# A change to a kernel

A Trainium2 kernel in raw Bass. Each change is traced through the code before it is run; then its result is given, and at the end why.

## The inputs

From the reference program:

~~~python
D_MODEL = 2048
BATCH = 1
SEQ = 256
DEPTH = 1
N_MEM = 256
MLA_HEADS = 16
QK_NOPE_DIM = 128
QK_ROPE_DIM = 64
V_HEAD_DIM = 128
KV_LORA_RANK = 512
QK_HEAD_DIM = QK_NOPE_DIM + QK_ROPE_DIM
SOFTMAX_SCALE = QK_HEAD_DIM ** -0.5
ROPE_THETA = 10000.0
Q_BLOCK = 128
LRU_WIDTH = D_MODEL
LRU_BLOCKS = 16
LRU_BLOCK_DIM = LRU_WIDTH // LRU_BLOCKS
LRU_CONV_WIDTH = 4
LRU_C = 8.0
X_HEADS = 4
X_HEAD_DIM = 128
D_FF = 5632
FFN_CONV_WIDTH = 3
EPS = 1e-6
Q_COLS = MLA_HEADS * QK_HEAD_DIM
IN_SIZES = (Q_COLS, KV_LORA_RANK, QK_ROPE_DIM, LRU_WIDTH, LRU_WIDTH, D_MODEL, D_MODEL)
IN_COLS = sum(IN_SIZES)
IN_SPLIT_IDX = tuple(int(v) for v in np.cumsum(IN_SIZES)[:-1])
kernel_name = "hybrid_mla_rglru_gated_merge_layer"
~~~

The reference program's inputs, by name, type and shape:

~~~text
x: float32 [1, 256, 2048]
mem: float32 [1, 256, 2048]
positions: int32 [1, 256]
g_pre_mix: float32 [1, 2048]
g_post_mix: float32 [1, 2048]
w_in: float32 [1, 2048, 11840]
g_ckv: float32 [1, 512]
w_ukv: float32 [1, 512, 4096]
w_o_mla: float32 [1, 2048, 2048]
w_conv_lru: float32 [1, 4, 2048]
b_conv_lru: float32 [1, 2048]
w_rg: float32 [1, 16, 128, 128]
b_rg: float32 [1, 16, 128]
w_ig: float32 [1, 16, 128, 128]
b_ig: float32 [1, 16, 128]
lru_lambda: float32 [1, 2048]
w_o_lru: float32 [1, 2048, 2048]
w_out: float32 [1, 2048, 2048]
g_pre_x: float32 [1, 2048]
g_post_x: float32 [1, 2048]
g_mem: float32 [1, 2048]
w_cq: float32 [1, 2048, 512]
w_ck: float32 [1, 2048, 512]
w_cv: float32 [1, 2048, 512]
w_co: float32 [1, 512, 2048]
g_pre_ffn: float32 [1, 2048]
g_post_ffn: float32 [1, 2048]
w_up: float32 [1, 2048, 11264]
w_fconv: float32 [1, 3, 11264]
b_fconv: float32 [1, 11264]
w_down: float32 [1, 5632, 2048]
~~~

## The kernel

This version passes the check below. Parts that the changes do not touch are left out, as marked.

~~~python
from contextlib import ExitStack
import concourse.bass as bass
from concourse import mybir
F32 = mybir.dt.float32
F32R = mybir.dt.float32r
I32 = mybir.dt.int32
ALU = mybir.AluOpType
ACT = mybir.ActivationFunctionType
AX = mybir.AxisListType.X
P = 128
D = 2048
T = 256
KT = D // P
HEADS, NOPE, ROPE = 16, 128, 64
QH = NOPE + ROPE
RANK = 512
RT = RANK // P
# ... lines 18 to 24 left out
OFF_CKV = HEADS * QH
OFF_LX = OFF_CKV + RANK + ROPE
# ... lines 27 to 40 left out
G_PRE_MIX, G_POST_MIX, G_PRE_X, G_POST_X, G_MEM, G_PRE_FFN, G_POST_FFN, B_CONV = range(0, 128, 16)
W_CONV, B_RG, B_IG, LAM, G_CKV = 128, 192, 208, 224, 240
# ... lines 43 to 61 left out
    def t(self, i, j):
        return i * self.tiles + self.t0 + j
# ... lines 64 to 67 left out
class Tally:
    def __init__(self, eng, sem):
        self.eng, self.sem, self.n, self.off = eng, sem, 0, 0
    def mark(self, ins):
        ins.then_inc(self.sem, 1)
        self.n += 1
        return ins
    def now(self):
        return self.off + self.n
    def wait(self):
        self.eng.wait_ge(self.sem, self.now())
    def link(self, ins):
        self.mark(ins)
        self.wait()
PH_A = Phase(None, 1, [0] * 7 + [5])
PH_Q0 = Phase(PH_A, 1, [0, 0, 0, 3])
PH_UKV = Phase(PH_Q0, 2, [4] * 4)
PH_Q = Phase(PH_UKV, HEADS // 2 - 1, [0, 0, 0, 3])
# ... lines 86 to 100 left out
def build(nc, a, out):
    def w3(ap):
        return ap.rearrange("(k p) c -> p k c", p=P)
    w_in, w_ukv, w_om, w_ol, w_out = (w3(a[n][0]) for n in ("w_in", "w_ukv", "w_o_mla", "w_o_lru", "w_out"))
# ... lines 105 to 111 left out
    with ExitStack() as ctx:
        def sb(name, shape, dt=F32):
            return ctx.enter_context(nc.sbuf_tensor(name, shape, dt))
        def sem(name):
            return ctx.enter_context(nc.semaphore(name))
        raw = sb("raw", [P, SLOTS, 2048])
        wsp = sb("wsp", [P, SLOTS, 2, 2048], F32R)
        hsp = sb("hsp", [P, KT, 2 * T], F32R)
        asp = sb("asp", [P, KT, 2 * T], F32R)
        big_a = sb("big_a", [P, KT, T])
        big_b = sb("big_b", [P, KT, T])
        scr = sb("scr", [P, 4096])
        cr = sb("cr", [P, 4, T])
# ... lines 125 to 131 stand in the diff
        cur = sb("cur", [P, 512])
        st = sb("st", [P, 96])
        nst = sb("nst", [P, 4, 20])
        ps = ctx.enter_context(nc.psum_tensor("ps", [P, 8, 512], F32))
        def s(c, n=1):
            return scr[:, c * T:(c + n) * T]
        a_tok = big_a[:, :, :].rearrange("p (m k) t -> p m (k t)", m=2)
        b_tok = big_b[:, :, :].rearrange("p (m k) t -> p m (k t)", m=2)
        out_sb = raw[:, 0:2, :]
        x3_tok, y_tok = a_tok, b_tok
# ... lines 142 to 147 stand in the diff
        SQ = [s(10 + j) for j in range(4)]
        PR = [scr[:, 384 * e:384 * e + 384] for e in range(2)]
        PT = [scr[:, 2048 + 384 * e:2048 + 384 * e + 384] for e in range(2)]
        QRAW, QROPE, ROTT = s(11), s(12), s(13)
        QN = [s(14), s(15)]
        VC = scr[:, 768:1280].rearrange("p (m e d) -> p m e d", m=2, e=2)
        KC = [cur[:, e * T:(e + 1) * T] for e in range(2)]
        GW = cur[:, :].rearrange("p (g e j) -> p g e j", g=2, e=2)
        XR, XC, RG, IG = ([s(n), s(n + 1)] for n in (0, 2, 4, 6))
# ... lines 157 to 166 left out
        UR, UC = [s(0), s(1), s(4), s(5)], [s(2), s(3), s(6), s(7)]
        HID = [s(12), s(13)]
        landed = [sem(f"landed{n}") for n in range(SLOTS)]
        hi_done, lo_done, gemm_step = sem("hi_done"), sem("lo_done"), sem("gemm_step")
        cross_done, tile_out = sem("cross_done"), sem("tile_out")
        dve_self, pool_self = sem("dve_self"), sem("pool_self")
        x_in = [sem(f"x_in{n}") for n in range(8)]
        par_in, pos_in, gate_w_in, mem_in, x2_in = (
            sem(n) for n in ("par_in", "pos_in", "gate_w_in", "mem_in", "x2_in"))
# ... lines 176 to 181 stand in the diff
            sem(n) for n in ("ckv_sq", "ckv_sum", "ckv_norm", "ckv_hi", "ckv_lo"))
        var_ready, root_ready = sem("var_ready"), sem("root_ready")
        angle_ready, table_ready = sem("angle_ready"), sem("table_ready")
        rot_done, roped = sem("rot_done"), sem("roped")
        scores_done, neg_max, exps_done, sums_inv, probs_ready, probs_turned, probs_copied, pv_done, o_hi, o_lo = (
            sem(n) for n in ("scores_done", "neg_max", "exps_done", "sums_inv", "probs_ready", "probs_turned",
                             "probs_copied", "pv_done", "o_hi", "o_lo"))
        gate_done = sem("gate_done")
        conv_done, gates_mm, gates_act, lru_t, lru_root, lru_a, lru_scan, y_act, hrg, hrg_hi, hrg_lo = (
            sem(n) for n in ("conv_done", "gates_mm", "gates_act", "lru_t", "lru_root", "lru_a", "lru_scan",
                             "y_act", "hrg", "hrg_hi", "hrg_lo"))
        lru_rc = sem("lru_rc")
        olg_sig, merged_out, m_hi, m_lo = sem("olg_sig"), sem("merged_out"), sem("m_hi"), sem("m_lo")
        mem_sq, mem_scaled, mem_turned, mem_hi, mem_lo = (
            sem(n) for n in ("mem_sq", "mem_scaled", "mem_turned", "mem_hi", "mem_lo"))
        rms_ready = sem("rms_ready")
        g_mix_in, wo_mm, wo_sq, wo_gain = (sem(n) for n in ("g_mix_in", "wo_mm", "wo_sq", "wo_gain"))
        x2_out, x2_sq, x2_scale, x2_turned, x2_hi, x2_lo = (
            sem(n) for n in ("x2_out", "x2_sq", "x2_scale", "x2_turned", "x2_hi", "x2_lo"))
        g_x_in, co_mm, co_sq, co_gain, diag_made = (sem(n) for n in ("g_x_in", "co_mm", "co_sq", "co_gain", "diag_made"))
        x3_turned, x3_hi, x3_lo, x3_out, x3_sq, rr_mm = (
            sem(n) for n in ("x3_turned", "x3_hi", "x3_lo", "x3_out", "x3_sq", "rr_mm"))
        up_ready, up_bias, up_conv, gelu_done, hid_out, hid_hi, hid_lo = (
            sem(n) for n in ("up_ready", "up_bias", "up_conv", "gelu_done", "hid_out", "hid_hi", "hid_lo"))
        dn_done, y_out, g_in = sem("dn_done"), sem("y_out"), sem("g_in")
        fin_sq, fin_out = sem("fin_sq"), sem("fin_out")
# ... lines 208 to 224 left out
        def load_rows(eng, rows):
            eng.wait_ge(prow_zero, 1)
            for tile, at, name in rows:
                src = a[name]
                if name == "w_fconv":
                    for kk in range(3):
                        eng.dma_start(PROW[0:2 * FT, tile + kk, :], src[0, kk].rearrange("(r c) -> r c", c=P)).then_inc(par_in, 16)
                    continue
                if name == "w_conv_lru":
                    src = src[0].rearrange("k (r c) -> (k r) c", c=P)
                elif name in ("b_rg", "b_ig"):
                    src = src[0]
                else:
                    src = src[0].rearrange("(r c) -> r c", c=P)
                n = src.shape[0]
                eng.dma_start(PROW[at:at + n, tile, :], src).then_inc(par_in, 16)
        def xst(h, n):
            at = 64 + 8 * h + 2 * n
# ... lines 243 to 264 left out
        def _(sp):
            def piece(ph, i, c, k, cols, src):
                if not isinstance(i, int) or ph.p(i, c) >= SLOTS:
                    sp.wait_ge(lo_done, ph.p(i, c) - SLOTS + 1)
                slot = (ph.p0 + c) % SLOTS
                dst = raw[:, slot, 0:k * cols].rearrange("p (k c) -> p k c", k=k)
                sp.dma_start(dst, src).then_inc(landed[slot], 16)
# ... lines 272 to 274 left out
            def plain(ph, w, base=0):
                def body(i):
                    for c in range(4):
                        wide(ph, i, c, w, i * 512 + base + (c // 2) * T)
                rounds(sp, ph, body)
            def q_cols(ph, unit0):
                def body(i):
                    for c in range(4):
# ... lines 283 to 294 stand in the diff
                    piece(PH_UKV, i, c, RT, 512, w_ukv[:, :, bass.ds(i * 2048 + c * 512, 512)])
            rounds(sp, PH_UKV, ukv)
            q_cols(PH_Q, 1)
            plain(PH_GM, w_in, OFF_GM)
            plain(PH_OM, w_om)
            def lru(i):
                for c in range(4):
                    wide(PH_LRU, i, c, w_in, i * T + (OFF_LX if c < 2 else OFF_LY))
# ... lines 303 to 327 left out
            sp.wait_ge(lo_done, PIECES)
            sp.dma_start(g_row, a["g_post_ffn"].to_broadcast([P, D])).then_inc(g_in, 16)
            for m in range(2):
                for b in range(4):
                    sp.wait_ge(fin_out, 4 * m + b + 1)
                    cols = slice(b * 512, (b + 1) * 512)
                    sp.dma_start(out_tok[:, m, cols], out_sb[:, m, cols]).then_inc(out_stored, 16)
            sp.wait_ge(out_stored, 128)
        @block.tensor
        def _(pe):
            last_in = {}
            def enter(ph, banks):
                need = max([last_in[b] + 1 for n, b in enumerate(banks)
                            if b in last_in and last_in[b] > ph.t0 + n - len(banks)] or [0])
                if need:
                    pe.wait_ge(tile_out, need)
                for n, b in enumerate(banks):
                    last_in[b] = ph.t_end - len(banks) + n
            def claim(ph, i, j, back=4):
                if not isinstance(i, int) or ph.t(i, j) >= back:
                    pe.wait_ge(tile_out, ph.t(i, j) + 1 - back)
# ... lines 349 to 388 left out
            def wide_unit(ph, i, u, src, between=None, ready=None):
                for c in (2 * u, 2 * u + 1):
                    wide_piece(ph, i, c, src, ready, paced=ready is not None)
                    if between:
                        between(c)
            def plain(ph, src):
                enter(ph, [0, 1, 2, 3])
                def body(i):
# ... lines 397 to 411 stand in the diff
                mm.then_inc(done, 1)
            def turn_x(ks):
                for k in ks:
                    if k % 4 == 0:
# ... lines 416 to 422 stand in the diff
                slot = c % SLOTS
                wv = [wsp[:, slot, part, 0:2 * (RANK + ROPE)].rearrange("p (k c) -> p k c", k=2) for part in range(2)]
                pe.wait_ge(x_lo, 2 * c + 2)
                for j in range(5):
                    for k in range(2):
                        def lhs(part, _, k=k, j=j):
                            at = min(j * P, RANK + ROPE - P)
                            return wv[part][:, k, at:at + P]
                        f, l = c == 0 and k == 0, c == 7 and k == 1
# ... lines 432 to 437 stand in the diff
                    if c == 0:
                        claim(ph, i, n, 3)
                    def lhs(part, k):
                        w = wsp[:, c % SLOTS, part, 0:8 * QH].rearrange("p (k c) -> p k c", k=4)
                        return w[:, k, j * P:(j + 1) * P]
                    feature_tile(ph, i, c, n, j, c % SLOTS, lhs, 4 * c, 4, hsp, c == 0, c == 3, c == 3 or n == 2)
# ... lines 444 to 453 stand in the diff
            q_piece(PH_Q0, 0, 0)
            ckv_stats()
            for c in range(1, 4):
                q_piece(PH_Q0, 0, c)
            def ukv(i):
                for c in range(4):
                    arrive(PH_UKV, i, c)
                    wv = [wsp[:, c, part, :].rearrange("p (k e c) -> p k e c", k=RT, e=2) for part in range(2)]
# ... lines 462 to 465 left out
                    both = wsp[:, c, :, :].rearrange("p h (k e c) -> p h k e c", k=RT, e=2)
                    for m in range(2):
                        claim(PH_UKV, i, 4 * c + 2 + m)
                        def rhs(k, two):
                            return both[:, :, k, :, P:2 * P] if two else wv[0][:, k, :, P:2 * P]
                        token_tile(PH_UKV, 2 + m, m, rhs, 0, RT, asp, True, True, True)
            pe.wait_ge(ckv_lo, RT)
            enter(PH_UKV, [0, 1, 2, 3])
# ... lines 474 to 495 stand in the diff
                    for b in range(3):
                        mm = pe.transpose(ps[:, 5 + 2 * e, b * P:(b + 1) * P], PR[e][:, b * P:(b + 1) * P], ident[:, :])
                    mm.then_inc(probs_turned, 1)
# ... lines 499 to 506 left out
            pe.wait_ge(tile_out, PH_UKV.t_end)
# ... lines 508 to 517 left out
            pe.wait_ge(o_lo, HEADS // 2)
# ... lines 519 to 536 left out
            def o_lru(i):
                wide_unit(PH_OL, i, 0, hsp)
                pe.wait_ge(hrg_lo, KT)
# ... lines 540 to 551 left out
            for p in range(16):
# ... lines 553 to 555 left out
                if p == 8:
                    pe.wait_ge(mem_lo, KT)
                for k in (2 * (p % 8), 2 * (p % 8) + 1):
                    for m in range(2):
                        if p == 0 and k == 0:
                            pe.wait_ge(tile_out, PH_OL.t_end - 2 + 2 * m)
                        for b in range(2):
                            at = (k % 2) * 1024 + b * 512
# ... lines 564 to 661 left out
            for n, ((f0, fn), up, dn) in enumerate(zip(GROUPS, PH_UP, PH_DN)):
# ... lines 663 to 665 left out
                def up_round(i, first=False, second=False):
                    def x3_ready(k):
                        pe.wait_ge(x3_lo, KT + k + 1)
# ... lines 669 to 675 left out
                    if first:
                        pe.wait_ge(x3_lo, 2 * KT)
# ... lines 678 to 689 left out
                for k in range(fn - 4):
# ... lines 691 to 693 left out
                    for m in (1, 0):
                        if k == 0 and m == 0:
                            pe.wait_ge(tile_out, up.t_end)
# ... lines 697 to 715 left out
                    for b in range(4):
                        for c, k in enumerate(last_ks):
                            mm = dn_mm(c, k, 1, b, False, c == 3)
                        mm.then_inc(dn_done, 1)
# ... lines 720 to 727 stand in the diff
            def hi(ph, i, c):
                p0 = ph.p0 + c
                if isinstance(i, int) and ph.p(i, c) >= PIECES:
                    return
                if c >= SLOTS and c - SLOTS < ph.n:
                    act.wait_ge(gemm_step, ph.g(i, ph.used[c - SLOTS]))
                elif not isinstance(i, int) or ph.g(i, 0) > 0:
# ... lines 735 to 737 left out
                act.activation(wsp[:, p0 % SLOTS, 0, 0:n], raw[:, p0 % SLOTS, 0:n], ACT.Copy).then_inc(hi_done, 1)
            def cross(ph, i, j, slot=None, bank=None, scaled=None):
# ... lines 740 to 742 left out
                if not isinstance(i, int) or ph.t(i, j) >= 3:
                    act.wait_ge(tile_out, ph.t(i, j) - 2)
                if scaled is not None:
                    act.wait_ge(up_ready, scaled)
                act.activation(cr[:, slot, :], ps[:, bank, T:2 * T], ACT.Copy).then_inc(cross_done, 1)
# ... lines 748 to 755 left out
            act.wait_ge(consts_made, 1)
# ... lines 757 to 765 left out
            def x_high(ks):
                for k in ks:
                    act.wait_ge(x_turned, k - k % 2 + 2)
                    act.activation(hsp[:, k, 0:T], ps[:, 5 + k // 2 % 3, (k % 2) * T:(k % 2 + 1) * T], ACT.Copy,
                                   scale=par[:, G_PRE_MIX + k:G_PRE_MIX + k + 1]).then_inc(x_hi, 1)
            x_high(range(6))
            for c in range(8):
# ... lines 773 to 781 stand in the diff
                act.wait_ge(tile_out, j + 1)
# ... lines 783 to 792 stand in the diff
                               scale=par[:, G_CKV + j:G_CKV + j + 1]).then_inc(ckv_hi, 1)
            hi(PH_Q0, 0, 4)
            hi(PH_Q0, 0, 5)
            for n, b in enumerate(Q_ORDER):
                cross(PH_Q0, 0, n, slot=n, bank=b)
            def ukv(i):
                for c in range(4):
                    hi(PH_UKV, i, c + LEAD)
                    for j in range(4):
# ... lines 802 to 807 stand in the diff
                    act.wait_ge(neg_max, u * 2 + e + 1)
                    for q in range(2):
                        n = 2 * e + q
                        blk = PR[e][:, P * q:P * q + P * (q + 1)]
                        act.activation(blk, blk, ACT.Exp, bias=st[:, 12 + n:13 + n],
                                       accum_out=st[:, 16 + n:17 + n]).then_inc(exps_done, 1)
                between(0)
                hi(ph, i, 4)
                for e in range(2):
                    act.wait_ge(probs_turned, u * 2 + e + 1)
                    act.activation(PT[e], ps[:, 5 + 2 * e, 0:384], ACT.Copy).then_inc(probs_copied, 1)
# ... lines 819 to 821 left out
                act.activation(asp[:, bass.ds(u * 2, 2), 0:T], ps[:, 6, :].rearrange("p (e t) -> p e t", e=2),
                               ACT.Copy).then_inc(o_hi, 1)
# ... lines 824 to 828 left out
            def gm_tiles(i, part):
                for e in range(2):
                    cross(PH_GM, i, 2 * part + e)
                for e in range(2):
                    act.wait_ge(tile_out, PH_GM.t(i, 2 * part + e + 1))
# ... lines 834 to 846 left out
            for m in range(2):
                act.activation(scr[:, 2048:4096], b_tok[:, m, :], ACT.Square, accum_out=st[:, m:m + 1]).then_inc(mem_sq, 1)
# ... lines 849 to 851 left out
            def y_gelu(i):
                for e in range(2):
                    act.wait_ge(tile_out, PH_LRU.t(i, 0) + 3 + e)
                    act.activation(YY[e], YY[e], ACT.Gelu_apprx_tanh).then_inc(y_act, 1)
            def y_hi(i):
                for e in range(2):
                    act.wait_ge(hrg, i * 2 + e + 1)
                    act.activation(asp[:, bass.ds(i * 2 + e, 1), 0:T].rearrange("p a t -> p (a t)"), YY[e],
                                   ACT.Copy).then_inc(hrg_hi, 1)
            def lru(i):
# ... lines 862 to 871 left out
                for e in range(2):
                    act.wait_ge(gates_mm, i * 2 + e + 1)
                    for g, (buf, b) in enumerate(((RG, B_RG), (IG, B_IG))):
                        act.activation(buf[e], ps[:, 4 + e, g * T:(g + 1) * T], ACT.Sigmoid,
                                       bias=par[:, bass.ds(i * 2 + b + e, 1)]).then_inc(gates_act, 1)
                for e in range(2):
                    act.wait_ge(gates_act, i * 4 + 2 * e + 2)
                    act.activation(TH[e], RG[e], ACT.Tanh, scale=par[:, bass.ds(i * 2 + LAM + e, 1)]).then_inc(lru_t, 1)
# ... lines 880 to 913 left out
            def mem_high(ks):
                for k in ks:
                    act.wait_ge(mem_turned, k - k % 2 + 2)
                    act.activation(asp[:, k, 0:T], ps[:, 4 + (k // 2) % 4, (k % 2) * T:(k % 2 + 1) * T], ACT.Copy,
                                   scale=par[:, G_MEM + k:G_MEM + k + 1]).then_inc(mem_hi, 1)
# ... lines 919 to 940 left out
            def x2_high(ks):
                for k in ks:
                    act.wait_ge(x2_turned, k - k % 2 + 2)
                    act.activation(hsp[:, k, 0:T], ps[:, 4 + (k // 2) % 4, (k % 2) * T:(k % 2 + 1) * T], ACT.Copy,
                                   scale=par[:, G_PRE_X + k:G_PRE_X + k + 1]).then_inc(x2_hi, 1)
# ... lines 946 to 1004 left out
            def x3_high(m, groups):
                for n in groups:
                    bank, k0, kn = X3_BANKS[m][n]
                    act.wait_ge(x3_turned, 4 * m + n + 1)
                    for k in range(k0, k0 + kn):
                        act.activation(asp[:, k, m * P:(m + 1) * P], ps[:, bank, (k - k0) * P:(k - k0 + 1) * P], ACT.Copy,
                                       scale=par[:, G_PRE_FFN + k:G_PRE_FFN + k + 1]).then_inc(x3_hi, 1)
# ... lines 1012 to 1024 left out
            for n, ((f0, fn), up, dn) in enumerate(zip(GROUPS, PH_UP, PH_DN)):
                def up_round(i, first=False, split=False):
# ... lines 1027 to 1062 left out
                    for e in range(2):
                        act.wait_ge(hid_out, i * 2 + f0 + e + 1)
                        act.activation(hsp[:, bass.ds(i * 2 + e, 1), 0:T].rearrange("p a t -> p (a t)"), HID[e],
                                       ACT.Copy).then_inc(hid_hi, 1)
# ... lines 1067 to 1078 left out
            for m in range(2):
                for b in range(4):
                    act.wait_ge(y_out, 8 * (len(GROUPS) - 1) + 4 * m + b + 1)
                    act.activation(sq_junk[:, b * 512:(b + 1) * 512], y_tok[:, m, b * 512:(b + 1) * 512], ACT.Square,
                                   accum_out=st[:, 40 + 4 * m + b:41 + 4 * m + b]).then_inc(fin_sq, 1)
                root(9 + m, st[:, 4 + m:5 + m], st[:, 2 + m:3 + m])
        @block.vector
        def _(dve):
            own = Tally(dve, dve_self)
            def lo(ph, i, c):
                p0 = ph.p0 + c
                if isinstance(i, int) and ph.p(i, c) >= PIECES:
                    return
                dve.wait_ge(hi_done, ph.p(i, c) + 1)
                n, slot = piece_size(ph, c), p0 % SLOTS
                dve.tensor_tensor(wsp[:, slot, 1, 0:n], raw[:, slot, 0:n], wsp[:, slot, 0, 0:n].bitcast(F32),
                                  ALU.subtract).then_inc(lo_done, 1)
# ... lines 1096 to 1102 left out
            def small_rms(n, src_sem, count):
                dve.wait_ge(src_sem, count)
                dve.tensor_scalar(st[:, 2:4], st[:, 0:2], 1.0 / D, EPS, ALU.mult, ALU.add).then_inc(var_ready, 1)
                dve.wait_ge(root_ready, n)
                newton(st[:, 2:4], st[:, 4:6], st[:, 6:8], st[:, 26:28])
            def newton(v, root_, r0, r):
# ... lines 1109 to 1112 left out
                ins = dve.tensor_tensor(r, r, r0, ALU.mult)
                ins.then_inc(rms_ready, 1)
                rms_n[0] += 1
                dve.wait_ge(rms_ready, rms_n[0])
            rms_n = [0]
            def rms(n, sum_sem, count, bank, width):
                dve.wait_ge(sum_sem, count)
# ... lines 1120 to 1132 stand in the diff
                own.link(dve.tensor_reduce(v, nst[:, norm, 0:8].rearrange("p (m b) -> p m b", m=2)[:, ms, :], AX, ALU.add))
                dve.tensor_scalar(v, v, 1.0 / D, EPS, ALU.mult, ALU.add).then_inc(var_ready, 1)
# ... lines 1135 to 1140 stand in the diff
                    dve.tensor_scalar(x, x, nst[:, 3, 14 + m:15 + m], None, ALU.mult).then_inc(x_scaled, 1)
            def x_low(ks):
                for k in ks:
                    dve.wait_ge(x_hi, k - k % 2 + 2)
                    dve.scalar_tensor_tensor(out=hsp[:, k, T:2 * T], in0=ps[:, 5 + k // 2 % 3, (k % 2) * T:(k % 2 + 1) * T],
# ... lines 1146 to 1174 stand in the diff
                    own.link(dve.tensor_scalar(SIN, COS, 1.0 / (2 * PI), MAGIC, ALU.mult, ALU.add))
                    own.link(dve.tensor_scalar(SIN, SIN, -MAGIC, None, ALU.add))
                    for part in TWO_PI:
                        own.link(dve.scalar_tensor_tensor(out=COS, in0=SIN, scalar=-part, in1=COS, op0=ALU.mult, op1=ALU.add))
                    own.link(dve.tensor_scalar(SIN, COS, 3.1415925, -3.1415925, ALU.min, ALU.max))
                    own.link(dve.scalar_tensor_tensor(out=COS, in0=SIN, scalar=-1.0, in1=SIN, op0=ALU.mult, op1=ALU.max))
                    dve.tensor_scalar(COS, COS, -1.0, PI / 2, ALU.mult, ALU.add).then_inc(angle_ready, 2)
            for j in range(RT):
                add(PH_A, 0, j, CKV[j], slot=(j + 3) % 4, bank=j).then_inc(tile_out, 1)
            dve.wait_ge(cross_done, 5)
# ... lines 1185 to 1198 stand in the diff
            dve.wait_ge(tile_out, 5)
            rotate(1, KR, KRAW)
            for j in range(RT):
                dve.wait_ge(ckv_hi, j + 1)
                dve.scalar_tensor_tensor(out=asp[:, j, T:2 * T], in0=CKV[j], scalar=par[:, G_CKV + j:G_CKV + j + 1],
# ... lines 1204 to 1209 stand in the diff
                         2: [(low, QN[1], high), (high, QRAW, high)]}
                for n, b in enumerate(Q_ORDER):
                    dve.wait_ge(cross_done, ph.t(i, n) + 1)
                    if b == 0:
                        ins = dve.tensor_tensor(QN[0], ps[:, b, 0:T], cr[:, n, :], ALU.add)
                    else:
                        for src, dst, to in moves[b]:
                            ins = dve.tensor_tensor(dst[to, :], ps[src, b, 0:T], cr[src, n, :], ALU.add)
                    ins.then_inc(tile_out, 1)
            q_out(PH_Q0, 0)
            def ukv(i):
                for c in range(4):
                    lo(PH_UKV, i, c + LEAD)
                    for j in range(2):
                        add(PH_UKV, i, 4 * c + j, tile_at(big_a, i * 8 + 2 * c + j)).then_inc(tile_out, 1)
                    for m in range(2):
                        add(PH_UKV, i, 4 * c + 2 + m, b_tok[:, m, bass.ds(i * 1024 + c * T, T)]).then_inc(tile_out, 1)
# ... lines 1227 to 1235 stand in the diff
                    own.link(dve.scalar_tensor_tensor(out=PR[e], in0=ps[:, 3 + e, 0:384], scalar=SCALE, in1=mask[:, :],
                                                      op0=ALU.mult, op1=ALU.add))
                    own.mark(dve.tensor_reduce(st[:, 8 + 2 * e:9 + 2 * e], PR[e][:, 0:P], AX, ALU.max))
                    own.link(dve.tensor_reduce(st[:, 9 + 2 * e:10 + 2 * e], PR[e][:, P:3 * P], AX, ALU.max))
                    dve.tensor_scalar(st[:, 12 + 2 * e:14 + 2 * e], st[:, 8 + 2 * e:10 + 2 * e], -1.0, None,
                                      ALU.mult).then_inc(neg_max, 1)
                for e in range(2):
                    dve.wait_ge(exps_done, u * 4 + 2 * e + 2)
                    dve.reciprocal(st[:, 20 + 2 * e:22 + 2 * e], st[:, 16 + 2 * e:18 + 2 * e]).then_inc(sums_inv, 1)
# ... lines 1245 to 1249 left out
                dve.tensor_tensor(asp[:, bass.ds(u * 2, 2), T:2 * T], ps[:, 6, :].rearrange("p (e t) -> p e t", e=2),
                                  asp[:, bass.ds(u * 2, 2), 0:T].bitcast(F32), ALU.subtract).then_inc(o_lo, 1)
# ... lines 1252 to 1256 left out
            def gm_tiles(i, part):
                for e in range(2):
                    add(PH_GM, i, 2 * part + e, tile_at(big_a, i * 4 + 2 * part + e)).then_inc(tile_out, 1)
# ... lines 1260 to 1266 left out
            for m in range(2):
                dve.tensor_scalar(b_tok[:, m, :], b_tok[:, m, :], st[:, 26 + m:27 + m], None, ALU.mult).then_inc(mem_scaled, 1)
            dve.wait_ge(gate_done, KT)
            n0 = own.n
            def om(i):
                own.n, own.off = n0, i * 4
                for c in range(4):
                    lo(PH_OM, i, c + LEAD)
                    if c % 2:
                        for e in range(2):
                            own.mark(add(PH_OM, i, c - 1 + e, cr[:, c - 1 + e, :]))
                        for e in range(2):
                            dve.wait_ge(dve_self, own.now() - 1 + e)
                            g = tile_at(big_a, i * 4 + c - 1 + e)
                            dve.tensor_tensor(g, g, cr[:, c - 1 + e, :], ALU.mult).then_inc(tile_out, 1)
# ... lines 1282 to 1284 left out
            def lru(i):
# ... lines 1286 to 1289 left out
                for e in range(2):
                    add(ph, i, e, XR[e]).then_inc(tile_out, 1)
                for e in range(2):
                    dve.wait_ge(tile_out, ph.t(i, e) + 1)
                    own.mark(dve.tensor_scalar(XC[e], XR[e], par[:, bass.ds(i * 2 + W_CONV + 48 + e, 1)],
                                               par[:, bass.ds(i * 2 + B_CONV + e, 1)], ALU.mult, ALU.add))
                for d in (1, 2, 3):
                    for e in range(2):
                        dve.wait_ge(dve_self, own.now() - 1 + (e if d == 3 else 0))
                        ins = dve.scalar_tensor_tensor(out=XC[e][:, d:T], in0=XR[e][:, 0:T - d],
                                                       scalar=par[:, bass.ds(i * 2 + W_CONV + 16 * (3 - d) + e, 1)],
                                                       in1=XC[e][:, d:T], op0=ALU.mult, op1=ALU.add)
                        if d == 3:
                            ins.then_inc(conv_done, 1)
# ... lines 1304 to 1445 left out
            def x3_low(m, groups):
                for n in groups:
                    bank, k0, kn = X3_BANKS[m][n]
# ... lines 1449 to 1470 left out
            for n, ((f0, fn), up, dn) in enumerate(zip(GROUPS, PH_UP, PH_DN)):
                n0 = own.n
                def up_round(i, first=False, split=False):
# ... lines 1474 to 1476 left out
                    def unit(v):
# ... lines 1478 to 1480 left out
                        for e in range(2):
                            m = i * 2 + f0 + e + v * FT
                            dve.wait_ge(up_bias, i * 4 + 2 * f0 + 2 * v + e + 1)
                            buf, src = UC[2 * v + e], UR[2 * v + e]
                            own.mark(dve.scalar_tensor_tensor(out=buf[:, 1:T], in0=src[:, 0:T - 1], scalar=col(W_F + P, m),
                                                              in1=buf[:, 1:T], op0=ALU.mult, op1=ALU.add))
                        for e in range(2):
                            m = i * 2 + f0 + e + v * FT
                            dve.wait_ge(dve_self, own.now() - 1 + e)
                            buf, src = UC[2 * v + e], UR[2 * v + e]
# ... lines 1491 to 1526 left out
                base = [own.n]
# ... lines 1528 to 1535 left out
                def dn_y(m, b):
# ... lines 1537 to 1540 left out
                    y, src = y_tok[:, m, b * 512:(b + 1) * 512], ps[:, 4 * m + b, :]
                    if n == 0:
                        dve.tensor_copy(y, src).then_inc(y_out, 1)
                    else:
                        dve.tensor_tensor(y, y, src, ALU.add).then_inc(y_out, 1)
# ... lines 1546 to 1561 left out
            def fin_rms(m):
# ... lines 1563 to 1565 left out
                dve.tensor_scalar(v, st[:, 48 + m:49 + m], 1.0 / D, EPS, ALU.mult, ALU.add).then_inc(var_ready, 1)
# ... lines 1567 to 1584 left out
            fin_rms(1)
            own.wait()
            for b in range(4):
                fin(1, b)
# ... lines 1589 to 1606 stand in the diff
                                         channel_multiplier=1)
                ins.then_inc(mask_made, 1)
            def attention(u):
                if not isinstance(u, int):
                    pool.wait_ge(pv_done, u)
                pool.tensor_copy(cur[:, :].rearrange("p (e t) -> p e t", e=2), big_a[:, bass.ds(u * 2, 2), :]).then_inc(kv_cur, 1)
                pool.tensor_copy(scr[:, 768:1280].rearrange("p (m d) -> p m d", m=2), b_tok[:, :, bass.ds(u * T, T)]).then_inc(kv_cur, 1)
# ... lines 1614 to 1620 left out
            pool.wait_ge(tile_out, PH_UKV.t_end)
# ... lines 1622 to 1647 left out
            def o_lru(i):
                own.n, own.off = n1, i * 2
                for e in range(2):
                    pool.wait_ge(olg_sig, i * 2 + e + 1)
                    pool.wait_ge(tile_out, PH_OL.t(i, 2 + e) + 1)
# ... lines 1653 to 1667 left out
NAMES = ["x", "mem", "positions", "g_pre_mix", "g_post_mix", "w_in", "g_ckv", "w_ukv", "w_o_mla", "w_conv_lru",
         "b_conv_lru", "w_rg", "b_rg", "w_ig", "b_ig", "lru_lambda", "w_o_lru", "w_out", "g_pre_x", "g_post_x",
         "g_mem", "w_cq", "w_ck", "w_cv", "w_co", "g_pre_ffn", "g_post_ffn", "w_up", "w_fconv", "b_fconv", "w_down"]
def kernel(**inputs):
    import numpy as np
    import concourse.bacc as bacc
    from concourse.bass_utils import run_bass_kernel_spmd
# ... lines 1675 to 1681 stand in the diff
    build(nc, aps, out)
    r = run_bass_kernel_spmd(nc, [{f"in_{name}": v for name, v in arrays.items()}], core_ids=[0])
    return r.results[0]["out"]
~~~

## The check

Each version is built for the chip and then run in the instruction-level simulator with its race detector on. The run must end, and the outputs must be finite and agree with the reference within bounds. A version can fail by a data race, a semaphore race, a deadlock, NaN or inf, wrong values, a read of memory that it has not written, or a refusal by the build. The simulator fills memory that was never written with NaN and refuses most reads of bytes that still belong to an earlier tile.

## Change 1, to the kernel above

~~~diff
--- before.py
+++ after.py
@@ -125,7 +125,6 @@
         par = sb("par", [P, 6 * P])
         ident = sb("ident", [P, P])
         ones = sb("ones", [P, P])
-        rotm = sb("rotm", [P, P])
         mask = sb("mask", [P, 3 * P])
         pos_i = sb("pos_i", [P, T], I32)
         invf = sb("invf", [P, 1])
@@ -142,6 +141,7 @@
         g_row, sq_junk = raw[:, 2, :], raw[:, 3, :]
         yg = scr[:, :].rearrange("p (m d) -> p m d", m=2)
         PROW = scr[:, 0:6 * P].rearrange("p (t c) -> p t c", c=P)
+        GROW = scr[:, 6 * P:7 * P]
         CKV = [s(j) for j in range(RT)]
         KRAW, KR, COS, SIN = s(4), s(5), s(6), s(7)
         RV, RS = s(8), s(9)
@@ -176,6 +176,7 @@
         out_stored = sem("out_stored")
         consts_made, prow_zero, mask_made = sem("consts_made"), sem("prow_zero"), sem("mask_made")
         lam_exp, kv_cur = sem("lam_exp"), sem("kv_cur")
+        g_in0, g_turned, g_ready = sem("g_in0"), sem("g_turned"), sem("g_ready")
         par_turned, par_ready = sem("par_turned"), sem("par_ready")
         x_sq, x_scaled, x_turned, x_hi, x_lo = (sem(n) for n in ("x_sq", "x_scaled", "x_turned", "x_hi", "x_lo"))
         ckv_sq, ckv_sum, ckv_norm, ckv_hi, ckv_lo = (
@@ -283,12 +284,19 @@
                         piece(ph, i, c, 4, 2 * QH, w_in[:, 4 * c:4 * c + 4, bass.ds(i * (2 * QH) + unit0 * 2 * QH, 2 * QH)])
                 rounds(sp, ph, body)
             load_x(sp, 0)
-            load_rows(sp, [(2, 0, "w_fconv"), (5, 0, "b_fconv"), (0, G_PRE_MIX, "g_pre_mix"), (0, G_PRE_X, "g_pre_x"),
-                           (0, G_MEM, "g_mem"), (0, G_PRE_FFN, "g_pre_ffn")])
+            sp.wait_ge(prow_zero, 1)
+            sp.dma_start(GROW[0:KT, :], a["g_pre_mix"][0].rearrange("(r c) -> r c", c=P)).then_inc(g_in0, 16)
+            def first_cols(c):
+                piece(PH_A, 0, c, 2, RANK + ROPE, w_in[:, 2 * c:2 * c + 2, OFF_CKV:OFF_LX])
+            first_cols(0)
+            first_cols(1)
+            load_rows(sp, [(0, G_PRE_X, "g_pre_x"), (0, G_MEM, "g_mem"), (0, G_PRE_FFN, "g_pre_ffn"), (0, B_CONV, "b_conv_lru"),
+                           (1, 0, "w_conv_lru"), (1, B_RG - P, "b_rg"), (1, B_IG - P, "b_ig"), (1, LAM - P, "lru_lambda"),
+                           (1, G_CKV - P, "g_ckv"), (2, 0, "w_fconv"), (5, 0, "b_fconv")])
             sp.dma_start(pos_i[:, :], a["positions"].to_broadcast([P, T])).then_inc(pos_in, 16)
             sp.dma_start(invf[:, :], a["inv_freq"]).then_inc(pos_in, 16)
-            for c in range(8):
-                piece(PH_A, 0, c, 2, RANK + ROPE, w_in[:, 2 * c:2 * c + 2, OFF_CKV:OFF_LX])
+            for c in range(2, 8):
+                first_cols(c)
             q_cols(PH_Q0, 0)
             def ukv(i):
                 for c in range(4):
@@ -397,15 +405,13 @@
                     for u in range(2):
                         wide_unit(ph, i, u, src)
                 rounds(pe, ph, body)
-            pe.wait_ge(consts_made, 4)
+            pe.wait_ge(consts_made, 2)
             def warm(count):
                 for _ in range(count):
                     pe.transpose(ps[:, 7, 0:P], ident[:, :], ident[:, :])
-            warm(28)
-            pe.wait_ge(par_in, 16 * 14)
-            for n in range(6):
-                mm = pe.transpose(ps[:, 4 + n // 4, (n % 4) * P:(n % 4 + 1) * P], PROW[:, n, :], ident[:, :])
-                mm.then_inc(par_turned, 1)
+            warm(24)
+            pe.wait_ge(g_in0, 16)
+            pe.transpose(ps[:, 4, 0:P], GROW, ident[:, :]).then_inc(g_turned, 1)
             def turn(src_tok, k, bank, col, done):
                 for m in range(2):
                     mm = pe.transpose(ps[:, bank, col + m * P:col + (m + 1) * P], src_tok[:, m, k * P:(k + 1) * P], ident[:, :])
@@ -416,7 +422,7 @@
                         pe.wait_ge(x_scaled, k // 2 + 2)
                     turn(a_tok, k, 5 + k // 2 % 3, (k % 2) * T, x_turned)
             warm(16)
-            pe.wait_ge(par_ready, 2)
+            pe.wait_ge(g_ready, 1)
             turn_x(range(6))
             for c in range(8):
                 arrive(PH_A, 0, c)
@@ -432,6 +438,12 @@
                         feature_tile(PH_A, 0, c, j, j, slot, lhs, 2 * c + k, 1, hsp, f, l, l or (c < 7 and j == 4 and k == 1))
                 if c < 5:
                     turn_x((2 * c + 6, 2 * c + 7))
+                if c == 6:
+                    pe.wait_ge(par_in, 16 * 13)
+                    pe.wait_ge(x_lo, KT)
+                    for n in range(6):
+                        mm = pe.transpose(ps[:, 5 + n // 4, (n % 4) * P:(n % 4 + 1) * P], PROW[:, n, :], ident[:, :])
+                    mm.then_inc(par_turned, 1)
             def q_piece(ph, i, c):
                 arrive(ph, i, c)
                 for n, j in enumerate(Q_ORDER):
@@ -444,10 +456,8 @@
             def ckv_stats():
                 pe.wait_ge(ckv_sq, RT)
                 for j in range(RT):
-                    mm = pe.matmul(ps[:, 5, 0:T], ones[:, :], SQ[j], start=(j == 0), stop=(j == RT - 1))
+                    mm = pe.matmul(ps[:, 7, 0:T], ones[:, :], SQ[j], start=(j == 0), stop=(j == RT - 1))
                 mm.then_inc(ckv_sum, 1)
-                pe.wait_ge(tile_out, 5)
-                pe.matmul(ps[:, 6, 0:T], rotm[:, :], KRAW, start=True, stop=True).then_inc(rot_done, 1)
             for j in range(5):
                 last_in[j] = j
             enter(PH_Q0, Q_ORDER)
@@ -474,22 +484,27 @@
             rounds(pe, PH_UKV, ukv)
             def attention(u, between):
                 between(0)
-                pe.wait_ge(tile_out, PH_Q.t(u, 0) - 1)
-                pe.wait_ge(roped, u + 1)
-                if not isinstance(u, int) or u:
-                    pe.wait_ge(o_lo, u)
-                pe.matmul(ps[:, 6, 0:T], rotm[:, :], QRAW, start=True, stop=True).then_inc(rot_done, 1)
                 between(1)
                 pe.wait_ge(roped, u + 2)
                 pe.wait_ge(kv_cur, u * 2 + 2)
-                for e in range(2):
-                    rope = slice(64 * e, 64 * e + 64)
-                    for q in range(2):
-                        kn = P * (q + 1)
-                        o = ps[:, 3 + e, P * q:P * q + kn]
-                        pe.matmul(o, QN[e][:, q * P:(q + 1) * P], KC[e][:, 0:kn], start=True, stop=False)
-                        mm = pe.matmul(o, QROPE[rope, q * P:(q + 1) * P], KR[rope, 0:kn], start=False, stop=True)
-                    mm.then_inc(scores_done, 1)
+                def score_out(e, q):
+                    return ps[:, 3 + e, P * q:P * q + P * (q + 1)]
+                def nope(e, q):
+                    return pe.matmul(score_out(e, q), QN[e][:, q * P:(q + 1) * P], KC[e][:, 0:P * (q + 1)],
+                                     start=(q == 0), stop=(q == 1))
+                def rope(e, q):
+                    rows = slice(64 * e, 64 * e + 64)
+                    pe.matmul(score_out(e, q), QROPE[rows, q * P:(q + 1) * P], KR[rows, 0:P * (q + 1)],
+                              start=(q == 1), stop=(q == 0))
+                for e in range(2):
+                    nope(e, 0)
+                for q in range(2):
+                    for e in range(2):
+                        rope(e, q)
+                for e in range(2):
+                    nope(e, 1).then_inc(scores_done, 1)
+                if not isinstance(u, int) or u:
+                    pe.wait_ge(o_lo, u)
                 between(2)
                 for e in range(2):
                     pe.wait_ge(probs_ready, u * 4 + 2 * e + 2)
@@ -720,8 +735,6 @@
         @block.scalar
         def _(act):
             load_x(act, 1)
-            load_rows(act, [(0, B_CONV, "b_conv_lru"), (1, 0, "w_conv_lru"), (1, B_RG - P, "b_rg"), (1, B_IG - P, "b_ig"),
-                            (1, LAM - P, "lru_lambda"), (1, G_CKV - P, "g_ckv")])
             def root(n, out_, in_, scale=1.0):
                 act.wait_ge(var_ready, n)
                 act.activation(out_, in_, ACT.Sqrt, scale=scale).then_inc(root_ready, 1)
@@ -773,9 +786,6 @@
                 hi(PH_A, 0, c + LEAD)
                 if c < 5:
                     x_high((2 * c + 6, 2 * c + 7))
-                if c == 5:
-                    act.wait_ge(par_ready, 4)
-                    act.activation(st[:, 48:64], st[:, 32:48], ACT.Exp, scale=-1.0).then_inc(lam_exp, 1)
             for j in range(5):
                 cross(PH_A, 0, j, slot=(j + 3) % 4, bank=j)
             for j in range(RT):
@@ -783,10 +793,18 @@
                 act.activation(SQ[j], CKV[j], ACT.Square).then_inc(ckv_sq, 1)
             hi(PH_Q0, 0, 2)
             root(2, RS, RV)
+            def half_turn(src):
+                for at in (0, 64):
+                    for to, frm in ((at, at + 32), (at + 32, at)):
+                        act.activation(ROTT[to:to + 32, :], src[frm:frm + 32, :], ACT.Copy).then_inc(rot_done, 1)
+            act.wait_ge(tile_out, 5)
+            half_turn(KRAW)
             hi(PH_Q0, 0, 3)
             act.wait_ge(angle_ready, 2)
             act.activation(SIN, SIN, ACT.Sin).then_inc(table_ready, 1)
             act.activation(COS, COS, ACT.Sin).then_inc(table_ready, 1)
+            act.wait_ge(par_ready, 4)
+            act.activation(st[:, 48:64], st[:, 32:48], ACT.Exp, scale=-1.0).then_inc(lam_exp, 1)
             for j in range(RT):
                 act.wait_ge(ckv_norm, j + 1)
                 act.activation(asp[:, j, 0:T], CKV[j], ACT.Copy,
@@ -802,6 +820,9 @@
                         cross(PH_UKV, i, 4 * c + j)
             rounds(act, PH_UKV, ukv)
             def attention(u, ph, i, between):
+                act.wait_ge(roped, u + 1)
+                act.wait_ge(tile_out, PH_Q.t(u, 0) - 1)
+                half_turn(QRAW)
                 hi(ph, i, 2)
                 hi(ph, i, 3)
                 for e in range(2):
@@ -1120,13 +1141,6 @@
                 dve.tensor_scalar(RV, ps[:, bank, 0:T], 1.0 / width, EPS, ALU.mult, ALU.add).then_inc(var_ready, 1)
                 dve.wait_ge(root_ready, n)
                 newton(RV, RS, RT0, RR)
-            dve.wait_ge(par_turned, 6)
-            dve.tensor_copy(par[:, 0:4 * P], ps[:, 4, :]).then_inc(par_ready, 1)
-            dve.tensor_copy(par[:, 4 * P:6 * P], ps[:, 5, 0:2 * P]).then_inc(par_ready, 1)
-            dve.wait_ge(par_ready, 2)
-            lam = par[:, LAM:LAM + KT]
-            dve.scalar_tensor_tensor(out=st[:, 32:48], in0=lam, scalar=-1.0, in1=lam, op0=ALU.mult, op1=ALU.max).then_inc(par_ready, 1)
-            dve.tensor_scalar(lam, lam, -4.0, 0.0, ALU.mult, ALU.max).then_inc(par_ready, 1)
             def tok_rms(n, norm, ms, sq_sem, count):
                 v, root_, r0, r = (nst[:, norm, at + ms.start:at + ms.stop] for at in (8, 10, 12, 14))
                 dve.wait_ge(sq_sem, count)
@@ -1135,6 +1149,8 @@
                 dve.wait_ge(root_ready, n)
                 newton(v, root_, r0, r)
             tok_rms(1, 3, slice(0, 2), x_sq, 8)
+            dve.wait_ge(g_turned, 1)
+            dve.tensor_copy(par[:, 0:KT], ps[:, 4, 0:KT]).then_inc(g_ready, 1)
             def x_scale(b):
                 for m in range(2):
                     x = a_tok[:, m, quarter(b)]
@@ -1146,29 +1162,19 @@
                                              scalar=par[:, G_PRE_MIX + k:G_PRE_MIX + k + 1], in1=hsp[:, k, 0:T].bitcast(F32),
                                              op0=ALU.mult, op1=ALU.subtract).then_inc(x_lo, 1)
             x_scale(0)
+            lo(PH_A, 0, 0)
+            x_low(range(2))
             x_scale(1)
-            lo(PH_A, 0, 0)
-            x_low(range(6))
+            x_low(range(2, 4))
             lo(PH_A, 0, 1)
-            x_scale(2)
-            x_scale(3)
+            x_low(range(4, 6))
             for c in range(8):
+                if c < 2:
+                    x_scale(2 + c)
                 lo(PH_A, 0, c + LEAD)
                 if c < 5:
                     x_low((2 * c + 6, 2 * c + 7))
-                if c == 6:
-                    e_, s_, s2, p_ = st[:, 48:64], st[:, 32:48], st[:, 64:80], st[:, 80:96]
-                    dve.wait_ge(lam_exp, 1)
-                    own.link(dve.tensor_scalar(s_, e_, 2.0, None, ALU.add))
-                    own.link(dve.reciprocal(s_, s_))
-                    own.link(dve.tensor_tensor(s_, s_, e_, ALU.mult))
-                    own.link(dve.tensor_tensor(s2, s_, s_, ALU.mult))
-                    own.link(dve.tensor_scalar(p_, s2, 1.0 / 17, None, ALU.mult))
-                    for n in (15, 13, 11, 9, 7, 5, 3):
-                        own.link(dve.scalar_tensor_tensor(out=p_, in0=p_, scalar=1.0 / n, in1=s2, op0=ALU.add, op1=ALU.mult))
-                    own.link(dve.scalar_tensor_tensor(out=p_, in0=p_, scalar=1.0, in1=s_, op0=ALU.add, op1=ALU.mult))
-                    own.link(dve.scalar_tensor_tensor(out=lam, in0=p_, scalar=8.0, in1=lam, op0=ALU.mult, op1=ALU.add))
-                if c == 3:
+                if c == 5:
                     dve.wait_ge(pos_in, 32)
                     own.link(dve.tensor_copy(COS, pos_i[:, :]))
                     own.link(dve.tensor_scalar(COS, COS, invf[:, 0:1], None, ALU.mult))
@@ -1185,14 +1191,21 @@
             for to in (0, 64):
                 ins = dve.tensor_tensor(KRAW[to:to + 64, :], ps[64:P, 4, 0:T], cr[64:P, 3, :], ALU.add)
             ins.then_inc(tile_out, 1)
+            dve.wait_ge(par_turned, 1)
+            dve.tensor_copy(par[:, KT:4 * P], ps[:, 5, KT:4 * P]).then_inc(par_ready, 1)
+            dve.tensor_copy(par[:, 4 * P:6 * P], ps[:, 6, 0:2 * P]).then_inc(par_ready, 1)
+            dve.wait_ge(par_ready, 2)
+            lam = par[:, LAM:LAM + KT]
+            dve.scalar_tensor_tensor(out=st[:, 32:48], in0=lam, scalar=-1.0, in1=lam, op0=ALU.mult, op1=ALU.max).then_inc(par_ready, 1)
+            dve.tensor_scalar(lam, lam, -4.0, 0.0, ALU.mult, ALU.max).then_inc(par_ready, 1)
             lo(PH_Q0, 0, 2)
-            rms(2, ckv_sum, 1, 5, RANK)
+            rms(2, ckv_sum, 1, 7, RANK)
             for j in range(RT):
                 dve.tensor_tensor(CKV[j], CKV[j], RR, ALU.mult).then_inc(ckv_norm, 1)
             lo(PH_Q0, 0, 3)
             def rotate(n, dst, src):
-                dve.wait_ge(rot_done, n)
-                own.link(dve.tensor_tensor(ROTT, ps[:, 6, 0:T], SIN, ALU.mult))
+                dve.wait_ge(rot_done, 4 * n)
+                own.link(dve.tensor_tensor(ROTT, ROTT, SIN, ALU.mult))
                 own.link(dve.tensor_tensor(dst, src, COS, ALU.mult))
                 dve.tensor_tensor(dst, dst, ROTT, ALU.add).then_inc(roped, 1)
             dve.wait_ge(table_ready, 2)
@@ -1204,6 +1217,17 @@
                                          in1=asp[:, j, 0:T].bitcast(F32), op0=ALU.mult, op1=ALU.subtract).then_inc(ckv_lo, 1)
             lo(PH_Q0, 0, 4)
             lo(PH_Q0, 0, 5)
+            e_, s_, s2, p_ = st[:, 48:64], st[:, 32:48], st[:, 64:80], st[:, 80:96]
+            dve.wait_ge(lam_exp, 1)
+            own.link(dve.tensor_scalar(s_, e_, 2.0, None, ALU.add))
+            own.link(dve.reciprocal(s_, s_))
+            own.link(dve.tensor_tensor(s_, s_, e_, ALU.mult))
+            own.link(dve.tensor_tensor(s2, s_, s_, ALU.mult))
+            own.link(dve.tensor_scalar(p_, s2, 1.0 / 17, None, ALU.mult))
+            for n in (15, 13, 11, 9, 7, 5, 3):
+                own.link(dve.scalar_tensor_tensor(out=p_, in0=p_, scalar=1.0 / n, in1=s2, op0=ALU.add, op1=ALU.mult))
+            own.link(dve.scalar_tensor_tensor(out=p_, in0=p_, scalar=1.0, in1=s_, op0=ALU.add, op1=ALU.mult))
+            own.link(dve.scalar_tensor_tensor(out=lam, in0=p_, scalar=8.0, in1=lam, op0=ALU.mult, op1=ALU.add))
             def q_out(ph, i):
                 low, high = slice(0, 64), slice(64, P)
                 moves = {1: [(low, QRAW, low), (high, QN[1], low)],
@@ -1227,9 +1251,8 @@
             rounds(dve, PH_UKV, ukv)
             def attention(u, ph, i, between, per=0):
                 own.off = u * per
+                rotate(u + 2, QROPE, QRAW)
                 lo(ph, i, 2)
-                dve.wait_ge(tile_out, PH_Q.t(u, 0) - 1)
-                rotate(u + 2, QROPE, QRAW)
                 lo(ph, i, 3)
                 for e in range(2):
                     dve.wait_ge(scores_done, u * 2 + e + 1)
@@ -1589,18 +1612,12 @@
         @block.gpsimd
         def _(pool):
             own = Tally(pool, pool_self)
-            pool.memset(scr[:, 0:6 * P], 0.0).then_inc(prow_zero, 1)
+            pool.memset(scr[:, 0:7 * P], 0.0).then_inc(prow_zero, 1)
             own.mark(pool.memset(ident[:, :], 0.0))
-            own.mark(pool.memset(rotm[:, :], 0.0))
             own.link(pool.memset(mask[:, :], 0.0))
             pool.memset(ones[:, :], 1.0).then_inc(consts_made, 1)
             pool.affine_select(out=ident[:, :], in_=ident[:, :], compare_op=ALU.not_equal, fill=1.0, base=0,
                                pattern=[[-1, P]], channel_multiplier=1).then_inc(consts_made, 1)
-            rv = rotm[:, :].rearrange("p (g h j) -> p g h j", g=2, h=2)
-            for h, fill in ((0, -1.0), (1, 1.0)):
-                ins = pool.affine_select(out=rv[:, :, h, :], in_=rv[:, :, h, :], compare_op=ALU.not_equal, fill=fill,
-                                         base=-32 if h == 0 else 0, pattern=[[-64, 2], [-1, 32]], channel_multiplier=1)
-                ins.then_inc(consts_made, 1)
             for q in range(2):
                 blk = mask[:, 2 * q * P:(2 * q + 1) * P]
                 ins = pool.affine_select(out=blk, in_=blk, compare_op=ALU.is_ge, fill=NEG, base=0, pattern=[[-1, P]],
@@ -1675,7 +1692,8 @@
     nc = bacc.Bacc("TRN2", target_bir_lowering=False, num_devices=1, dynamic_dma_scratch_size=1024)
     arrays = {name: np.ascontiguousarray(inputs[name]) for name in NAMES}
     freq = np.float32(10000.0) ** (-np.arange(0, ROPE, 2, dtype=np.float32) / np.float32(ROPE))
-    arrays["inv_freq"] = np.tile(freq.astype(np.float32), 4).reshape(P, 1)
+    freq = freq.astype(np.float32)
+    arrays["inv_freq"] = np.concatenate([-freq, freq, -freq, freq]).reshape(P, 1)
     aps = {name: nc.dram_tensor(f"in_{name}", v.shape, mybir.dt.from_np(v.dtype), kind="ExternalInput").ap()
            for name, v in arrays.items()}
     out = nc.dram_tensor("out", (1, T, D), F32, kind="ExternalOutput").ap()
~~~

### Trace

1. Hunks in order.
- `rotm` is removed. `GROW` = scr cols 768:896 (inside `s(3)`). New semaphores are `g_in0`, `g_turned`, `g_ready`.
- SP: `g_pre_mix` goes to GROW, then PH_A pieces 0 and 1, then all parameter rows, positions, pieces 2..7.
- PE start: `consts_made` 2, GROW transposed into bank 4, then a wait on `g_ready`. The six PROW transposes move to c == 6, banks 5 and 6.
- PE: `ckv_stats` moves to bank 7. Both rotm matmuls go. Scores are reordered and the `o_lo` wait is later.
- ACT: loses `load_rows`; gains `half_turn` (`ROTT`, `rot_done` +4); the lam Exp is later.
- DVE: GROW copy, new `x_scale`/`x_low` order, later par copy and lam chain, `rotate` waits 4n and works in ROTT, and `rotate` comes first in attention.
- Pool: larger memset, no rotm. Host: signed `inv_freq`.

2. GROW: does everything exist before it is read? Pool zeroes 0:7P and raises `prow_zero`; SP waits for it, then loads rows 0..15; PE waits `g_in0` 16. `consts_made` now totals 2 (ones, ident), so PE has ident. DVE copies `ps[:, 4, 0:KT]` to par 0:16. PE waits `g_ready` 1 before `turn_x`, so ACT, through `x_turned`, and DVE, through `x_hi`, see the gain. Bank 4 is next written by PH_A tile 4, after that wait.

3. par count: nine single loads before `w_fconv`, three for it, one for `b_fconv`: 13, and PE waits 16 * 13. PROW tile 0 rows 0..15 stay at the memset zero, and the copy starts at `KT`, so par 0:16 keeps its gain.

4. Do late PROW transposes meet CKV, which shares s(0)..s(2)? CKV[j] is written by `add` after PH_A, whose last products (c == 7) follow the transposes on PE, and MATMULs complete in order. GROW in CKV[3] was read earlier still. The wait inside `add` is not printed, but it has to cover c == 7.

5. Banks 5 and 6 at c == 6: pairs 6 (k 12, 13) and 7 (k 14, 15) last used 5 and 6. `pe.wait_ge(x_lo, KT)` covers DVE's reads, and each `x_low` waited on `x_hi`, which covers ACT's. x_lo reaches 16 at DVE c = 4, before its pos wait at c = 5. `par_turned` is now raised once, on the last transpose, and DVE waits for 1.

6. Bank 7 for ckv_stats: last turned by k = 10, 11, already released by x_lo 16. `rms(2, ckv_sum, 1, 7, RANK)` reads the same bank. DVE may be reading banks 5 and 6 then, which are different banks.

7. Can the new x order deadlock? Turns k 0..3 need x_scaled 2 (`x_scale(0)`). DVE then does `lo` 0 and `x_low(range(2))`, needing x_hi 2; ACT's `x_high` follows x_turned 2. `x_scale(1)` gives 4 for k = 4. At PE c = 0 turns 6 and 7 reuse bank 5 after x_lo 2. At c = 1, k = 8 needs 6, from `x_scale(2)` at DVE c = 0. At c = 3, k = 12 needs 8, from DVE c = 1. ACT's first hi pieces precede `x_high(range(6))`, since the loop adds LEAD. SP's piece 4 needs only lo_done 1 if SLOTS is 4. No cycle appears.

8. Does `half_turn(KRAW)` overwrite SQ[3], which is also s(13) = ROTT? PE reads SQ[3] for ckv_sum. ACT first runs `root(2, RS, RV)`, waiting var_ready 2, which DVE raises only after ckv_sum. That read has finished. KRAW is covered by tile_out 5. RT0 and RR, used by DVE's newton at that moment, are defined in left-out lines; an alias with s(13) cannot be excluded there.

9. Rotation values: rotm gave out[j] = -x[j+32] and out[32+j] = x[j]. ROTT rows 0..31 hold x[32..63], and SIN there is negative from `-freq`; rows 32..63 take +sin. COS is built from -|angle| + pi/2, so it is even. The clamp covers both signs. Does rounding by MAGIC hold for negative quotients? Its value is left out; a constant of 1.5 * 2^23 kind would hold. The ACT copies use 32 partitions at starts 0/32/64/96, SBUF to SBUF.

10. rot_done: K gives 4 and n = 1 waits 4; u = 0 gives 8 and n = 2 waits 8; u = 7 gives 36 and n = 9 waits 36. All increments come from ACT, a strict FIFO. ACT waits `roped, u + 1`, so DVE has finished with ROTT.

11. DVE lost its `tile_out` wait before reading QRAW. ACT waits the same `PH_Q.t(u, 0) - 1` before half_turn and DVE waits on ACT, so QRAW is complete. DVE's next write to QRAW follows `rotate` in program order, and rotate has waited for ACT's read.

12. QROPE: PE's rotm matmul used to order the new write behind old scores. Now DVE has waited both scores_done values of unit u-1. Each is raised by `nope(e, 1)`, issued after every `rope`, and PE completes in order. Closed for the middle units; unit 0 has no old scores.

13. Scores by bank: bank 3 receives nope(0,0) start on cols 0:128, rope(0,0) accumulates, rope(0,1) start on 128:384, nope(0,1) accumulates. The second start clears the bank's bits only after group 0 has ended, and the Trainium skill's PSUM page says bits, not data, are cleared. The ropes of row tile 0 write only bank 3 and those of row tile 64 only bank 4, so the concurrent ropes never share a bank, which that page forbids.

14. Removed PE waits: `o_lo` now stands before `between(2)`, still ahead of the pv writes to bank 6. Banks 3 and 4 rely on roped u+2, which DVE raises after its unit u-1 reads; for u = 0 it comes after all UKV adds, which waited on ACT's crosses. PE's dropped tile_out 5 is replaced by q_piece's claims of 3, 4, 5. ACT starting attention with half_turn needs only earlier DVE work, so pieces 2 and 3 are delayed, not blocked.

15. lam: DVE raises par_ready to 4 before rms(2), ahead of ACT's Exp. ACT's root(2), Sin, Exp order meets DVE's rms, rotate, ckv_lo, lam order without a cycle. G_CKV col 240 is in the first copy, behind par_ready 4 for ACT. st 32:96 has no printed user in between.

16. Forecast: no fault is found. The riskiest new access is ACT's write of ROTT over SQ[3], closed by `root(2, RS, RV)`; the remaining doubt lies in unseen RT0, RR and MAGIC. The version is expected to pass.

Verdict before the run: it passes the check (chance of passing: 79 in 100).

### Result

The version passed the check. It also gave the right result on a Trainium2 chip.

## Why change 1 passed

A near version failed with a data race:

~~~text
PsumBankConflict: PSUM bank conflict (core 0): PE WRITE(ps) and the earlier DVE READ(ps) both use PSUM bank 5, partitions 0-31, and nothing orders them: the earlier instruction is DVE instruction #59 and engine PE is only synchronized with DVE instructions through #58.
Prior Instruction I-7802 : DVE TensorCopy wait:S[par_turned]>=1 out=[dt.float32@par_set+16:[[768, 128], [1, 496]]] in=[dt.float32@ps_set+2576:[[4096, 128], [1, 496]]]  update:S[par_ready]++1
[cut]
~~~

From that version to this one:

~~~diff
--- before.py
+++ after.py
@@ -457,5 +457,5 @@
                 pe.wait_ge(ckv_sq, RT)
                 for j in range(RT):
-                    mm = pe.matmul(ps[:, 5, 0:T], ones[:, :], SQ[j], start=(j == 0), stop=(j == RT - 1))
+                    mm = pe.matmul(ps[:, 7, 0:T], ones[:, :], SQ[j], start=(j == 0), stop=(j == RT - 1))
                 mm.then_inc(ckv_sum, 1)
             for j in range(5):
@@ -1200,5 +1200,5 @@
             dve.tensor_scalar(lam, lam, -4.0, 0.0, ALU.mult, ALU.max).then_inc(par_ready, 1)
             lo(PH_Q0, 0, 2)
-            rms(2, ckv_sum, 1, 5, RANK)
+            rms(2, ckv_sum, 1, 7, RANK)
             for j in range(RT):
                 dve.tensor_tensor(CKV[j], CKV[j], RR, ALU.mult).then_inc(ckv_norm, 1)
~~~

The easiest place to break was PSUM bank 5. The change moves the parameter transposes to c == 6, into banks 5 and 6, and DVE copies them out with `dve.tensor_copy(par[:, KT:4 * P], ps[:, 5, KT:4 * P])`, after the add that raises `tile_out` to 5. PE's next statistic follows `pe.wait_ge(ckv_sq, RT)`; neither that wait nor the `q_piece` claims (`tile_out` 3, 4, 5) cover a DVE copy issued later.

`mm = pe.matmul(ps[:, 7, 0:T], ones[:, :], SQ[j], ...)` keeps it right: bank 7 was last read for k = 10 and 11, and `pe.wait_ge(x_lo, KT)` covers that. `rms(2, ckv_sum, 1, 7, RANK)` reads the same bank.

The near version kept bank 5 in both lines. Its message names a DVE TensorCopy of 496 columns waiting on `par_turned`, which is 512 - 16, this copy. PE was synchronized only through DVE #58, and the copy is #59. The rule comes from the message and from the Trainium skill's PSUM page: two engines on one bank and quadrant must be ordered.

Before the change the copies ran early, from banks 4 and 5, and PE waited `pe.wait_ge(par_ready, 2)` before going on. That the near version collides on a chip is not run.

The trace in hindsight. The forecast was right. Step 6 decided the place that the near version broke: bank 7 is released by `x_lo` 16, and DVE "may be reading banks 5 and 6 then, which are different banks". Step 16 ranked ROTT over SQ[3] as riskier, but that access has its own wait.

Recounted: 9 + 3 + 1 = 13 loads; claims 3, 4, 5; `rot_done` 4, 8, 36; k = 12 to 15 in banks 5 and 6. 

Step 8 (RT0, RR), step 9 (MAGIC) and step 7 (SLOTS, LEAD) rested on left-out lines. The simulator pass settles these doubts for its race detector and value check, and the chip gave the right values.

To carry over. When a PSUM evacuation is moved later, check every following TensorE write to that bank for a wait that covers the moved copy itself; a semaphore raised by an earlier instruction of the same reader does not.
